# A change to a kernel

A Trainium2 kernel in Tile. Each change is traced through the code before it is run; then its result is given, and at the end why.

## The inputs

From the reference program:

~~~python
D_MODEL = 2048
BATCH = 1
SEQ = 512
DEPTH = 1
GRID_W = 64
R_HEADS = 16
R_HEAD_DIM = 64
R_WIDTH = R_HEADS * R_HEAD_DIM
DECAY_LORA = 64
ICLR_LORA = 64
A_Q_HEADS = 16
A_KV_HEADS = 4
A_HEAD_DIM = 64
A_GROUP = A_Q_HEADS // A_KV_HEADS
A_WIDTH = A_Q_HEADS * A_HEAD_DIM
A_KV_WIDTH = A_KV_HEADS * A_HEAD_DIM
AXIS_DIM = A_HEAD_DIM // 2
Q_BLOCK = 128
ROPE_THETA = 10000.0
N_BRANCHES = 2
NORM_EPS = 1e-6
GN_EPS = 64e-5
SHIFT_SIZES = (R_WIDTH, R_WIDTH, R_WIDTH, 2 * DECAY_LORA, 2 * ICLR_LORA)
SHIFT_WIDTH = 3 * R_WIDTH + 2 * DECAY_LORA + 2 * ICLR_LORA
REST_SIZES = (R_WIDTH, A_WIDTH, A_KV_WIDTH, A_KV_WIDTH, A_WIDTH, N_BRANCHES * D_MODEL)
D_IN = SHIFT_WIDTH + 2 * R_WIDTH // 2 * 1 + 2 * A_WIDTH + 2 * A_KV_WIDTH + N_BRANCHES * D_MODEL - R_WIDTH + R_WIDTH // 1 * 0
kernel_name = "hybrid_rwkv7_axial_gqa_gated_block"
_first_inputs = setup_inputs
_narrow_inputs = setup_inputs
~~~

The reference program's inputs, by name, type and shape:

~~~text
x: float32 [1, 512, 2048]
norm_g: float32 [1, 2048]
w_in: float32 [1, 2048, 11008]
shift_mu: float32 [1, 2, 3328]
w0: float32 [1, 2, 1024]
w_up: float32 [1, 2, 64, 1024]
a0: float32 [1, 2, 1024]
a_up: float32 [1, 2, 64, 1024]
k_k: float32 [1, 1024]
k_a: float32 [1, 1024]
r_k: float32 [1, 1024]
gn_w: float32 [1, 1024]
gn_b: float32 [1, 1024]
q_norm_g: float32 [1, 64]
k_norm_g: float32 [1, 64]
w_branch_rwkv: float32 [1, 1024, 2048]
w_branch_attn: float32 [1, 1024, 2048]
w_out: float32 [1, 2048, 2048]
final_norm_g: float32 [2048]
~~~

## The kernel

This version passes the check below.

~~~python
from contextlib import ExitStack, nullcontext
import numpy as np
import concourse.bass as bass
import concourse.tile as tile
from concourse import mybir
F32 = mybir.dt.float32
F32R = mybir.dt.float32r
AF = mybir.ActivationFunctionType
ALU = mybir.AluOpType
AX = mybir.AxisListType
PSUM = bass.MemoryType.PSUM
DRAM = bass.MemoryType.DRAM
T = 512
D = 2048
NKT = 16
C = 64
NC = T // C
NT = 8
NSTRIP = 86
HS = float(np.exp(-0.5))
NORM_EPS = 1e-6
GN_EPS = 64e-5
S_R, S_K, S_V, S_WD, S_AD, S_Z, S_Q, S_KA, S_VA, S_ZA, S_GR, S_GA = 0, 8, 16, 24, 25, 26, 34, 42, 44, 46, 54, 70
P_NG, P_MU0, P_MU1, P_W0, P_A0, P_KK, P_KA, P_RK, P_GW, P_GB, P_QG, P_KG = 0, 16, 42, 68, 84, 100, 108, 116, 124, 132, 140, 141
NPAR = 142
def constants():
    ident = np.eye(128, dtype=np.float32)
    s = np.arange(128)[:, None] % C
    t = np.arange(C)[None, :]
    mk = np.zeros((128, 2, 2, 2, C), np.float32)
    for d in range(2):
        strict = (t > s) if d == 0 else (t < s)
        incl = (t >= s) if d == 0 else (t <= s)
        mk[:, d, 0, 0], mk[:, d, 0, 1] = strict, incl
        mk[:, d, 1, 0], mk[:, d, 1, 1] = incl, strict
    reset = np.ones((128, T), np.float32)
    reset[:, ::C] = 0.0
    half = np.arange(128)[:, None] // C
    hs = (half == np.arange(2)[None, :]).astype(np.float32)
    blk = (half == np.arange(128)[None, :] // C).astype(np.float32)
    j = np.arange(32)[None, :]
    low = (np.arange(128)[:, None] % 32 > j).astype(np.float32)
    one = (np.arange(128)[:, None] % 32 == j).astype(np.float32)
    small = np.concatenate([ident, mk.reshape(128, 512), reset, hs, blk, low, one], axis=1)
    f32 = np.float32
    rows = T // 64
    row = np.repeat(np.arange(rows, dtype=f32), 64)
    col = np.tile(np.arange(64, dtype=f32), rows)
    freqs = (f32(10000.0) ** (-np.arange(0, 32, 2, dtype=f32) / f32(32))).astype(f32)
    ang = np.concatenate([row[:, None] * freqs, col[:, None] * freqs], axis=-1).astype(f32)
    cos, sin = np.cos(ang).astype(f32).T, np.sin(ang).astype(f32).T
    ch = (np.arange(128) % 64) // 2
    sign = np.where(np.arange(128) % 2 == 0, -1.0, 1.0).astype(f32)[:, None]
    rope = np.concatenate([cos[ch], sin[ch] * sign], axis=1)
    return np.ascontiguousarray(small), np.ascontiguousarray(rope)
K_ID, K_MK, K_RST, K_HS, K_BLK, K_LOW, K_ONE = 0, 128, 640, 1152, 1154, 1282, 1314
NCON = 1346
def layout(inputs):
    a = {n: np.asarray(v) for n, v in inputs.items()}
    cols = lambda v: v.reshape(-1, 128).T
    rep = lambda v: np.concatenate([v, v]).reshape(128, 1)
    mu = a["shift_mu"][0]
    par = np.concatenate([
        cols(a["norm_g"][0]), cols(mu[0]), cols(mu[1]),
        cols(a["w0"][0]), cols(a["a0"][0]),
        cols(a["k_k"][0]), cols(a["k_a"][0]), cols(a["r_k"][0]),
        cols(a["gn_w"][0]), cols(a["gn_b"][0]),
        rep(a["q_norm_g"][0]), rep(a["k_norm_g"][0])], axis=1)
    up = np.concatenate([a["w_up"][0], a["a_up"][0]])
    up = np.concatenate([up, up], axis=1)
    up = up.reshape(4, 128, NT, 128).transpose(2, 1, 0, 3)
    strips = lambda w, n: w.reshape(w.shape[0] // 128, 128, n, 128).transpose(2, 1, 0, 3)
    con, rope = constants()
    out = dict(
        x=a["x"][0], par=par, up=up,
        w_in=strips(a["w_in"][0], NSTRIP),
        wbr=strips(a["w_branch_rwkv"][0], 16),
        wba=strips(a["w_branch_attn"][0], 16),
        wo=a["w_out"][0].reshape(16, 128, 4, 512).transpose(2, 1, 0, 3),
        fg=np.broadcast_to(a["final_norm_g"][None], (128, D)),
        con=con, rope=rope)
    return {n: np.ascontiguousarray(v) for n, v in out.items()}
class Weave:
    UNIT = 650
    def __init__(self, dense):
        self.t = 0
        self.dense = dense
        self.tasks = []
        self.flags = {}
        self.seq = 0
    def flag(self, name, lag=0):
        self.flags[name] = self.t + lag
    def has(self, name):
        return name in self.flags and self.flags[name] <= self.t
    def add(self, prio, gen):
        self.tasks.append([prio, self.seq, self.t, None, gen])
        self.seq += 1
    def run(self, keep=False):
        while self.tasks or (not keep and not self.dense.empty()):
            ready = [k for k in self.tasks if k[2] <= self.t and (k[3] is None or self.has(k[3]))]
            if ready:
                k = min(ready)
                try:
                    cost, wait, need = next(k[4])
                    self.t += cost
                    k[2], k[3] = self.t + wait, need
                except StopIteration:
                    self.tasks.remove(k)
            elif self.dense.step(self):
                self.t += self.UNIT
            else:
                times = [k[2] for k in self.tasks if k[3] is None or k[3] in self.flags]
                times += [self.flags[k[3]] for k in self.tasks if k[3] in self.flags]
                times = [v for v in times if v > self.t]
                assert times, "stuck"
                self.t = min(times)
class Dense:
    AHEAD = 3
    def __init__(self, load, mult):
        self.load, self.mult = load, mult
        self.strips = []
        self.queue = []
        self.pending = None
    def add(self, spec, need=None):
        self.strips.append((need, spec))
    def empty(self):
        return not (self.strips or self.queue or self.pending)
    def _feed(self, weave):
        while len(self.queue) < self.AHEAD:
            if self.pending is None:
                for j, (need, spec) in enumerate(self.strips):
                    if need is None or weave.has(need):
                        del self.strips[j]
                        self.pending = [spec, 0]
                        if "pre" in spec:
                            spec["pre"]()
                        break
                else:
                    return
            spec, q = self.pending
            self.queue.append([spec, q, self.load(spec, q), 0])
            self.pending = [spec, q + 1] if q + 1 < spec["nq"] else None
    def step(self, weave):
        self._feed(weave)
        if not self.queue:
            return False
        part = self.queue[0]
        spec, q, w, j = part
        self.mult(spec, q, w, j)
        part[3] += 1
        if part[3] == 4:
            self.queue.pop(0)
            if q + 1 == spec["nq"]:
                spec["done"](spec["acc"])
                if "flag" in spec:
                    weave.flag(spec["flag"], 3000)
        return True
OPT = dict(manual=True, tls=True, sub="dve")
def context(nc):
    return tile.TileContext(nc, schedule_with_timeline_sim=OPT["tls"])
def emit(nc, tc, A, out, dbg=None):
    with (tc.manual_schedule(engines={mybir.EngineType.PE}) if OPT["manual"] else nullcontext()):
        emit_all(nc, tc, A, out, dbg)
def emit_all(nc, tc, A, out, dbg):
    ve, ac, po, pe, sp = nc.vector, nc.scalar, nc.gpsimd, nc.tensor, nc.sync
    def f(ap):
        return ap.bitcast(F32)
    def tap(name, ap):
        if dbg is not None and name in dbg:
            sp.dma_start(out=dbg[name], in_=ap)
    top = ExitStack()
    cp = top.enter_context(tc.tile_pool(name="cp", bufs=1))
    big = top.enter_context(tc.tile_pool(name="big", bufs=1))
    wp = top.enter_context(tc.tile_pool(name="wp", bufs=2))
    ps = top.enter_context(tc.tile_pool(name="ps", bufs=2, space=PSUM))
    dr = top.enter_context(tc.tile_pool(name="dr", bufs=1, space=DRAM))
    con = cp.tile([128, NCON], F32, name="con")
    par = cp.tile([128, NPAR], F32, name="par")
    ident = con[:, K_ID:K_ID + 128]
    mk = con[:, K_MK:K_MK + 512].rearrange("p (d e t) -> p d e t", d=2, e=2)
    rst = con[:, K_RST:K_RST + T]
    hs2 = con[:, K_HS:K_HS + 2]
    blk = cp.tile([128, 128], F32R, name="blk")
    der = cp.tile([128, 66], F32, name="der")
    mhalf = cp.tile([128, 16], F32, name="mhalf")
    c0 = der[:, 0:26]
    oka = der[:, 26:34]
    wah = der[:, 34:66]
    pc = lambda i: par[:, i:i + 1]
    ch = lambda ap: ap.rearrange("p (c t) -> p c t", t=C)
    lo_, hi_ = slice(0, 64), slice(64, 128)
    def rsqrt(dst, src, n):
        po.tensor_tensor(out=dst, in0=src, in1=mhalf[:, :n], op=ALU.pow)
    def split(dst_hi, dst_lo, src, eng=None):
        ac.copy(dst_hi, src)
        (eng or ve).tensor_tensor(out=dst_lo, in0=src, in1=f(dst_hi), op=ALU.subtract)
    fsp = dr.tile([NSTRIP - S_Z, 128, T], F32, name="fsp")
    osp = dr.tile([NT, 128, T], F32, name="osp")
    tsp = dr.tile([NT, 128, 4, T], F32, name="tsp")
    hh = big.tile([128, NKT, T], F32R, name="hh", tag="hi")
    hl = big.tile([128, NKT, T], F32R, name="hl", tag="lo")
    def load(spec, q):
        raw = wp.tile([128, 4, 128], F32, tag="raw", name="raw", bufs=4)
        sp.dma_start(out=raw, in_=spec["src"][:, q * 4:(q + 1) * 4, :])
        wh = wp.tile([128, 4, 128], F32R, tag="wh", name="wh", bufs=3)
        wl = wp.tile([128, 4, 128], F32R, tag="wl", name="wl", bufs=3)
        split(wh, wl, raw)
        return wh, wl
    def mult(spec, q, w, j):
        kt = q * 4 + j
        if kt == 0:
            spec["acc"] = ps.tile([128, T], F32, tag="acc", name="acc", bufs=2)
        acc, (xh, xl) = spec["acc"], spec["x"]
        last = kt == spec["nq"] * 4 - 1
        pe.matmul(acc, lhsT=w[0][:, j, :], rhs=xh[:, kt, :], start=(kt == 0), stop=False)
        pe.matmul(acc, lhsT=w[0][:, j, :], rhs=xl[:, kt, :], start=False, stop=False)
        pe.matmul(acc, lhsT=w[1][:, j, :], rhs=xh[:, kt, :], start=False, stop=last)
    dense = Dense(load, mult)
    W = Weave(dense)
    def strip(s, done, need=None, flag=None):
        spec = dict(src=A["w_in"][s], nq=4, x=(hh, hl), done=done)
        if flag:
            spec["flag"] = flag
        dense.add(spec, need)
    def shifted(acc, s, dst):
        ac.activation(dst, acc, AF.Copy, scale=c0[:, s:s + 1])
        ve.scalar_tensor_tensor(out=dst[:, 1:T], in0=acc[:, 0:T - 1], scalar=pc(P_MU0 + s), in1=dst[:, 1:T], op0=ALU.mult, op1=ALU.add)
        ve.scalar_tensor_tensor(out=dst[:, 0:T - 1], in0=acc[:, 1:T], scalar=pc(P_MU1 + s), in1=dst[:, 0:T - 1], op0=ALU.mult, op1=ALU.add)
    with tc.tile_pool(name="xp", bufs=1) as xp, tc.tile_pool(name="xps", bufs=3, space=PSUM) as xps:
        xt = []
        for tt in range(4):
            t_ = xp.tile([128, D], F32, name=f"x{tt}")
            sp.dma_start(out=t_, in_=A["x"][tt * 128:(tt + 1) * 128, :])
            xt.append(t_)
            if tt == 0:
                ac.dma_start(out=con, in_=A["con"])
                ac.dma_start(out=par, in_=A["par"])
        po.memset(mhalf, -0.5)
        ac.copy(blk, con[:, K_BLK:K_BLK + 128])
        ve.tensor_tensor(out=c0, in0=par[:, P_MU0:P_MU0 + 26], in1=par[:, P_MU1:P_MU1 + 26], op=ALU.add)
        ve.tensor_scalar(out=c0, in0=c0, scalar1=-1.0, scalar2=1.0, op0=ALU.mult, op1=ALU.add)
        ve.tensor_scalar(out=oka, in0=par[:, P_KA:P_KA + 8], scalar1=-1.0, scalar2=1.0, op0=ALU.mult, op1=ALU.add)
        ve.tensor_scalar(out=wah, in0=par[:, P_W0:P_W0 + 32], scalar1=0.5, scalar2=None, op0=ALU.mult)
        for tt in range(4):
            sq = xp.tile([128, D], F32, name="xsq", tag="xsq", bufs=1)
            ss = xp.tile([128, 2], F32, name=f"ss{tt}")
            ac.activation(sq, xt[tt], AF.Square, accum_out=ss[:, 0:1])
            ve.tensor_scalar(out=ss[:, 0:1], in0=ss[:, 0:1], scalar1=1.0 / D, scalar2=NORM_EPS, op0=ALU.mult, op1=ALU.add)
            rsqrt(ss[:, 1:2], ss[:, 0:1], 1)
            ve.tensor_scalar(out=xt[tt], in0=xt[tt], scalar1=ss[:, 1:2], scalar2=None, op0=ALU.mult)
        for kt in range(NKT):
            pt = xps.tile([128, T], F32, name="xT", tag="xT")
            for tt in range(4):
                pe.transpose(pt[:, tt * 128:(tt + 1) * 128], xt[tt][:, kt * 128:(kt + 1) * 128], ident)
            ac.activation(hh[:, kt, :], pt, AF.Copy, scale=pc(P_NG + kt))
            ve.scalar_tensor_tensor(out=hl[:, kt, :], in0=pt, scalar=pc(P_NG + kt), in1=f(hh[:, kt, :]), op0=ALU.mult, op1=ALU.subtract)
    ra = ExitStack()
    rw = ra.enter_context(tc.tile_pool(name="rw", bufs=1))
    pr_ = ra.enter_context(tc.tile_pool(name="psr", bufs=3, space=PSUM))
    def g_tile(nm):
        return pr_.tile([128, T], F32, tag="g", name=nm, bufs=3)
    def c_tile(nm):
        return pr_.tile([128, T], F32, tag="c", name=nm, bufs=3)
    AL = rw.tile([128, 2, NC, 2, 128], F32, name="AL")
    L2 = rw.tile([128, 2, NC, 2, 128], F32, name="L2")
    XP = rw.tile([128, 2, NC, 128], F32, name="XP")
    LQ = rw.tile([128, NC, 128], F32, name="LQ")
    po.memset(L2, 0.0)
    po.memset(XP, 0.0)
    po.memset(LQ, 0.0)
    L2b = L2.rearrange("p d c e (h t) -> p d c (e h) t", h=2)
    def temp(nm, dt=F32):
        return rw.tile([128, T], dt, name=nm, tag="e", bufs=4)
    st = rw.tile([128, 4, T], F32R, name="st", tag="bko")
    def lowrank_in(base, s):
        def done(acc):
            y = temp("lw")
            shifted(acc, s, y)
            if base == 0:
                ac.activation(y, y, AF.Tanh)
            for d in range(2):
                a0, b0 = (0, 64) if d == 0 else (64, 0)
                ac.copy(st[a0:a0 + 64, base + d], y[a0:a0 + 64])
                ve.tensor_tensor(out=st[b0:b0 + 64, base + d], in0=y[a0:a0 + 64], in1=f(st[a0:a0 + 64, base + d]), op=ALU.subtract)
        return done
    def lowrank():
        yield 0, 0, "ad"
        for i in range(NT):
            ur = rw.tile([128, 4, 128], F32, name="ur", tag="e", bufs=4)
            uh = rw.tile([128, 4, 128], F32R, name="uh", tag="e", bufs=4)
            ul = rw.tile([128, 4, 128], F32R, name="ul", tag="e", bufs=4)
            ac.dma_start(out=ur, in_=A["up"][i])
            split(uh, ul, ur)
            yield 0, 3000, None
            for j in range(4):
                pw = g_tile("pw")
                pe.matmul(pw, lhsT=uh[:, j, :], rhs=st[:, j], start=True, stop=False)
                pe.matmul(pw, lhsT=ul[:, j, :], rhs=st[:, j], start=False, stop=True)
                col = j * 8 + i
                la = temp("la0")
                ac.activation(la, pw, AF.Tanh, scale=0.5, bias=wah[:, col:col + 1])
                ac.dma_start(out=tsp[i, :, j], in_=la)
                yield 432, 600, None
            W.flag(f"low{i}", 3000)
        W.flag("low")
    rkv = {}
    def shift_strip(nm, i, s):
        def done(acc):
            dst = rw.tile([128, T], F32, name=nm, tag=nm)
            rkv[nm, i] = dst
            shifted(acc, s, dst)
        strip(s, done, need=None if i == 0 else f"B{i - 1}", flag=f"{nm}{i}")
    def filler(s):
        def done(acc):
            tg = wp.tile([128, T], F32, tag="tg", name="tg", bufs=2)
            if S_Q <= s < S_ZA:
                ac.copy(tg, acc)
            else:
                ac.activation(tg, acc, AF.Tanh, scale=0.5)
                if s < S_GR:
                    ve.scalar_tensor_tensor(out=tg, in0=tg, scalar=1.0, in1=acc, op0=ALU.add, op1=ALU.mult)
            ac.dma_start(out=fsp[s - S_Z], in_=tg)
        strip(s, done)
    fact = {}
    def stage_a(i):
        for nm in ("k", "r", "v"):
            yield 0, 0, f"{nm}{i}"
        yield 0, 0, f"low{i}"
        if i:
            yield 0, 0, f"B{i - 1}"
        k, r = rkv["k", i], rkv["r", i]
        la = rw.tile([128, 4, T], F32, name="la")
        sp.dma_start(out=la, in_=tsp[i])
        kk = rw.tile([128, T], F32, name="kk")
        sq = temp("sq")
        ac.activation(sq, k, AF.Square, scale=pc(P_KK + i))
        ac.activation(kk, k, AF.Copy, scale=pc(P_KK + i))
        yield 0, 1500, None
        pss = g_tile("pss")
        for tt in range(4):
            pe.matmul(pss[:, 2 * tt:2 * tt + 2], lhsT=sq[:, tt * 128:(tt + 1) * 128], rhs=hs2, start=True, stop=True)
        rs = rw.tile([128, 16], F32, name="rs")
        ve.tensor_scalar(out=rs[:, 0:8], in0=pss[:, 0:8], scalar1=1e-24, scalar2=None, op0=ALU.max)
        rsqrt(rs[:, 8:16], rs[:, 0:8], 8)
        rb = temp("rb").rearrange("p (t h c) -> p t h c", t=4, h=2)
        ve.tensor_copy(rb, rs[:, 8:16].rearrange("p (t h) -> p t h", h=2).unsqueeze(3).to_broadcast([128, 4, 2, C]))
        ve.tensor_scalar(out=la, in0=la, scalar1=0.5, scalar2=0.5, op0=ALU.mult, op1=ALU.add)
        yield 250, 4500, None
        prb = g_tile("prb")
        for tt in range(4):
            pe.transpose(prb[:, tt * 128:(tt + 1) * 128], rb[:, tt].rearrange("p h c -> p (h c)"), ident)
        ve.tensor_tensor(out=kk, in0=kk, in1=prb, op=ALU.mult)
        ks = rw.tile([128, T], F32, name="ks", bufs=2)
        dirs = []
        for d in range(2):
            sg, a = la[:, d], la[:, 2 + d]
            cs = rw.tile([128, T], F32, name=f"cs{d}")
            ve.tensor_tensor_scan(cs, rst, sg, 0.0, ALU.mult, ALU.add)
            if d == 0:
                po.tensor_tensor(out=sg, in0=cs, in1=sg, op=ALU.subtract)
                ci, ce = cs, sg
            else:
                ve.tensor_tensor(out=ch(cs), in0=ch(cs)[:, :, C - 1:C].to_broadcast([128, NC, C]), in1=ch(cs), op=ALU.subtract)
                po.tensor_tensor(out=sg, in0=cs, in1=sg, op=ALU.add)
                ci, ce = sg, cs
            ke = rw.tile([128, T], F32, name=f"ke{d}")
            ve.tensor_scalar(out=ke, in0=a, scalar1=pc(P_KA + i), scalar2=oka[:, i:i + 1], op0=ALU.mult, op1=ALU.add)
            po.tensor_tensor(out=ke, in0=ke, in1=k, op=ALU.mult)
            po.tensor_tensor(out=a, in0=a, in1=kk, op=ALU.mult)
            dirs.append((ci, ce, a, ke))
        po.tensor_tensor(out=ks, in0=dirs[0][3], in1=dirs[1][3], op=ALU.add)
        ve.scalar_tensor_tensor(out=ks, in0=r, scalar=pc(P_RK + i), in1=ks, op0=ALU.mult, op1=ALU.mult)
        fact[i] = (kk, ks, dirs)
        W.flag(f"A{i}", 6000)
        yield 428, 0, None
    def tile_task(i):
        yield 0, 0, f"A{i}"
        yield 0, 0, f"D{i - 1}" if i else "low"
        r, v = rkv["r", i], rkv["v", i]
        kk, ks, dirs = fact[i]
        BK = rw.tile([128, 2, NC, 128], F32, name="BK", tag="bko")
        PC = rw.tile([128, 2, NC], F32, name="PC")
        for d in range(2):
            ci, ce, b, ke = dirs[d]
            e = temp("e1")
            ac.activation(e, ce, AF.Exp, scale=-HS)
            for h0, eo, sl in ((0, 0, 0), (64, 1, 1)):
                ve.scalar_tensor_tensor(out=AL[h0:h0 + 64, d, :, eo, sl * C:(sl + 1) * C], in0=ch(kk)[h0:h0 + 64], scalar=-1.0,
                                        in1=ch(e)[h0:h0 + 64], op0=ALU.mult, op1=ALU.mult)
            e = temp("e2")
            ac.activation(e, ci, AF.Exp, scale=-HS)
            for h0, eo, sl in ((0, 0, 1), (64, 1, 0)):
                po.tensor_tensor(out=AL[h0:h0 + 64, d, :, eo, sl * C:(sl + 1) * C], in0=ch(r)[h0:h0 + 64], in1=ch(e)[h0:h0 + 64], op=ALU.mult)
            po.tensor_scalar(out=PC[:, d, :].unsqueeze(2), in0=ch(e)[:, :, C - 1:C] if d == 0 else ch(e)[:, :, 0:1],
                             scalar1=1.0, scalar2=0.0, op0=ALU.mult, op1=ALU.add)
            e = temp("e3")
            ac.activation(e, ci, AF.Exp, scale=HS)
            for src, s0 in ((b, 0), (ke, 1)):
                for h0 in (0, 64):
                    sl = s0 if h0 == 0 else 1 - s0
                    ve.tensor_tensor(out=BK[h0:h0 + 64, d, :, sl * C:(sl + 1) * C], in0=ch(src)[h0:h0 + 64], in1=ch(e)[h0:h0 + 64], op=ALU.mult)
        ch_, cl_ = temp("ch_", F32R), temp("cl_", F32R)
        split(ch_, cl_, ks, po)
        pv = g_tile("pv")
        for j in range(4):
            pe.transpose(pv[:, j * 128:(j + 1) * 128], v[:, j * 128:(j + 1) * 128], ident)
        VT = rw.tile([128, 4, 128], F32, name="VT")
        ac.copy(VT, pv.rearrange("p (j c) -> p j c", j=4))
        yield 428, 7500, None
        LB = rw.tile([128, 2, NC, C], F32, name="LB", tag="lb")
        for c in range(0, NC, 2):
            two = slice(c, c + 2)
            lr = []
            for eo in range(2):
                h0 = 64 * eo
                p_ = g_tile("lr").rearrange("p (d c t) -> p d c t", d=2, c=2)
                for d in range(2):
                    for j in range(2):
                        pe.matmul(p_[:, d, j, :], lhsT=BK[h0:h0 + 64, d, c + j, :], rhs=AL[h0:h0 + 64, d, c + j, eo, :], start=True, stop=True)
                lr.append(p_)
            m2 = lambda rows, eo, c0_, c1_: mk[rows, :, eo, c0_:c1_].unsqueeze(2).to_broadcast([64, 2, 2, c1_ - c0_])
            ac.copy(LB[lo_, :, two, :], lr[0][lo_, :, :, 0:C])
            ve.tensor_tensor(out=AL[hi_, :, two, 0, :], in0=lr[0][hi_], in1=m2(hi_, 0, 0, 128), op=ALU.mult)
            ve.tensor_tensor(out=L2[lo_, :, two, 0, C:128], in0=lr[0][lo_, :, :, C:128], in1=m2(lo_, 0, C, 128), op=ALU.mult)
            ac.copy(LB[hi_, :, two, :], lr[1][hi_, :, :, C:128])
            ve.tensor_tensor(out=AL[lo_, :, two, 1, :], in0=lr[1][lo_], in1=m2(lo_, 1, 0, 128), op=ALU.mult)
            ve.tensor_tensor(out=L2[hi_, :, two, 1, 0:C], in0=lr[1][hi_, :, :, 0:C], in1=m2(hi_, 1, 0, C), op=ALU.mult)
            yield 1720, 1000, None
        FT = rw.tile([128, 2, NC, 32], F32, name="FT")
        din = dr.tile([64, 32, 32], F32, name="din", bufs=2)
        dout = dr.tile([64, 32, 32], F32, name="dout", bufs=2)
        for q in range(4):
            b0 = (q % 2) * 32
            rows = slice(q * 32, q * 32 + 32)
            ve.transpose(FT[rows, 0], LB[rows, 0, :, b0:b0 + 32])
            ve.tensor_copy(FT[rows, 1], LB[rows, 1, :, b0:b0 + 32])
            sp.dma_start(out=din[q * 16:q * 16 + 16].rearrange("c s t -> s c t"), in_=FT[rows].rearrange("s d c t -> s (d c) t"))
        B = rw.tile([64, 32, 32], F32, name="B")
        sp.dma_start(out=B, in_=din)
        for q in range(4):
            rows = slice(q * 32, q * 32 + 32)
            ob, e0 = 32 - (q % 2) * 32, (q // 2) * 64
            ve.tensor_copy(LQ[rows, :, e0 + ob:e0 + ob + 32], LB[rows, q % 2, :, ob:ob + 32])
        tm = rw.tile([64, 256], F32, name="tm")
        se = ve if OPT["sub"] == "dve" else po
        for s in range(1, 31):
            n = 31 - s
            tv = tm[:, :n * s].rearrange("p (a b) -> p a b", b=s)
            se.tensor_tensor(out=tv, in0=B[:, s + 1:32, s:s + 1].to_broadcast([64, n, s]), in1=B[:, s:s + 1, 0:s].to_broadcast([64, n, s]), op=ALU.mult)
            se.tensor_tensor(out=B[:, s + 1:32, 0:s], in0=B[:, s + 1:32, 0:s], in1=tv, op=ALU.add)
        sp.dma_start(out=dout, in_=B)
        RR = rw.tile([128, 2, 2, NC, 32], F32, name="RR", tag="lb")
        Rs, RT = RR[:, 0], RR[:, 1]
        for q in range(4):
            rows = slice(q * 32, q * 32 + 32)
            sp.dma_start(out=Rs[rows].rearrange("s d c t -> s (d c) t"), in_=dout[q * 16:q * 16 + 16].rearrange("c s t -> s c t"))
        wide = lambda ap: ap.unsqueeze(1).to_broadcast([128, 2 * NC, 32])
        Rf = Rs.rearrange("p d c t -> p (d c) t")
        ve.tensor_tensor(out=Rf, in0=Rf, in1=wide(con[:, K_LOW:K_LOW + 32]), op=ALU.mult)
        ve.tensor_tensor(out=Rf, in0=Rf, in1=wide(con[:, K_ONE:K_ONE + 32]), op=ALU.add)
        ve.transpose(RT.rearrange("p d c t -> p (d c t)"), Rs.rearrange("p d c t -> p (d c t)"))
        XA = rw.tile([128, NC, 32], F32, name="XA")
        XB = rw.tile([128, NC, 32], F32, name="XB")
        X, XT = (Rs, RT), (RT, Rs)
        for q in range(4):
            rows = slice(q * 32, q * 32 + 32)
            ve.tensor_copy(XA[rows], X[q % 2][rows, q % 2])
        for q in range(4):
            rows = slice(q * 32, q * 32 + 32)
            ve.tensor_copy(XB[rows], XT[1 - q % 2][rows, 1 - q % 2])
            for d in range(2):
                ac.copy(XP[rows, d, :, q * 32:(q + 1) * 32], XT[d][rows, d])
        for d in range(2):
            for g in range(2):
                tb = g_tile("tb").rearrange("p (c h t) -> p c h t", c=4, h=2)
                for j in range(4):
                    pe.transpose(tb[:, j].rearrange("p h t -> p (h t)"), BK[:, d, 4 * g + j, :], ident)
                ac.copy(L2b[:, d, 4 * g:4 * g + 4, 0:4:3, :], tb)
                yield 428, 700, None
        pcf = g_tile("pcf")
        pe.matmul(pcf, lhsT=blk, rhs=ch_, start=True, stop=False)
        pe.matmul(pcf, lhsT=blk, rhs=cl_, start=False, stop=True)
        ve.tensor_tensor(out=ks, in0=pcf, in1=v, op=ALU.mult)
        W.flag(f"B{i}")
        yield 432, OPT.get("subwait", 34000), None
        pq = g_tile("pq").rearrange("p (c t) -> p c t", t=32)
        for c in range(NC):
            pe.matmul(pq[:, c, :], lhsT=LQ[:, c, :], rhs=XA[:, c, :], start=True, stop=True)
        for q in range(4):
            rows = slice(q * 32, q * 32 + 32)
            o0 = (q // 2) * 64 + 32 - (q % 2) * 32
            ac.copy(LQ[rows, :, o0:o0 + 32], pq[rows, 0:NC, :])
        yield 450, 1700, None
        px = g_tile("px").rearrange("p (c t) -> p c t", t=32)
        for c in range(NC):
            pe.matmul(px[:, c, :], lhsT=LQ[:, c, :], rhs=XB[:, c, :], start=True, stop=True)
        for q in range(4):
            rows = slice(q * 32, q * 32 + 32)
            o0 = (q // 2) * 64 + 32 - (q % 2) * 32
            ac.copy(XP[rows, q % 2, :, o0:o0 + 32], px[rows, 0:NC, :])
        yield 450, 0, None
        O = rw.tile([128, 2, 2 * NC, C], F32, name="O", tag="bko")
        SV = None
        for n in range(NC):
            cc = (n, NC - 1 - n)
            both = slice(n, 2 * NC - n, 2 * NC - 1 - 2 * n)
            if SV is None:
                SV = rw.tile([128, 2, 2, 2, C], F32, name="SV", bufs=2)
                po.memset(SV[0:64, :, 0, 0, :], 0.0)
                po.memset(SV[64:128, :, 1, 0, :], 0.0)
            for d in range(2):
                rv = (cc[d] % 2) * 64
                for eo, v0 in ((0, 64), (1, 0)):
                    src = VT[rv:rv + 64, cc[d] // 2, eo * C:(eo + 1) * C]
                    po.tensor_scalar(out=SV[v0:v0 + 64, d, eo], in0=src.unsqueeze(1).to_broadcast([64, 2, C]),
                                     scalar1=1.0, scalar2=0.0, op0=ALU.mult, op1=ALU.add)
            pa = c_tile("pa").rearrange("p (d e x) -> p d e x", d=2, e=4)
            for d in range(2):
                for eo in range(2):
                    pe.matmul(pa[:, d, eo, :], lhsT=AL[:, d, cc[d], eo, :], rhs=SV[:, d, eo, 0, :], start=True, stop=True)
            a0s = rw.tile([128, 2, C], F32, name="a0s", bufs=2)
            ac.copy(a0s[0:64], pa[0:64, :, 0, :])
            ac.copy(a0s[64:128], pa[64:128, :, 1, :])
            ac.copy(O[64:128, 0, both, :], pa[64:128, :, 0, :])
            ac.copy(O[0:64, 0, both, :], pa[0:64, :, 1, :])
            sd = rw.tile([128, 2, 2, C], F32, name="sd", bufs=2)
            if n < NC - 1:
                for d in range(2):
                    for eo in range(2):
                        h = slice(64 * eo, 64 * eo + 64)
                        po.tensor_scalar(out=sd[h, d, eo, :], in0=SV[h, d, eo, 0, :], scalar1=PC[h, d, cc[d]:cc[d] + 1], scalar2=0.0, op0=ALU.mult, op1=ALU.add)
            yield 450, 500, None
            pu = c_tile("pu").rearrange("p (d x) -> p d x", d=8)
            for d in range(2):
                pe.matmul(pu[:, d, :], lhsT=XP[:, d, cc[d], :], rhs=a0s[:, d, :], start=True, stop=True)
            ac.copy(SV[0:64, :, 0, 1, :], pu[0:64, 0:2, :])
            ac.copy(SV[64:128, :, 1, 1, :], pu[64:128, 0:2, :])
            yield 225, 500, None
            px2 = c_tile("px2").rearrange("p (d e x) -> p d e x", d=2, e=4)
            for d in range(2):
                for eo in range(2):
                    pe.matmul(px2[:, d, eo, :], lhsT=L2[:, d, cc[d], eo, :], rhs=SV[:, d, eo, 1, :], start=True, stop=True)
            if n < NC - 1:
                SN = rw.tile([128, 2, 2, 2, C], F32, name="SV", bufs=2)
                for d in range(2):
                    for eo in range(2):
                        h = slice(64 * eo, 64 * eo + 64)
                        ve.scalar_tensor_tensor(out=SN[h, d, eo, 0, :], in0=px2[h, d, eo, :], scalar=PC[h, d, cc[d]:cc[d] + 1], in1=sd[h, d, eo, :], op0=ALU.mult, op1=ALU.add)
                SV = SN
            ac.copy(O[64:128, 1, both, :], px2[64:128, :, 0, :])
            ac.copy(O[0:64, 1, both, :], px2[0:64, :, 1, :])
            if n < NC - 1:
                yield 450, 950, None
        ve.tensor_tensor(out=O[:, 0], in0=O[:, 0], in1=O[:, 1], op=ALU.add)
        ow = ch(temp("ow"))
        ve.tensor_tensor(out=ow, in0=O[:, 0, 0:NC, :], in1=O[:, 0, NC:2 * NC, :], op=ALU.add)
        W.flag(f"D{i}")
        W.add(2, stage_e(i, ow, ks))
        yield 450, 0, None
    def stage_e(i, ow, ks):
        s8 = rw.tile([128, 32], F32, name="s8")
        ve.tensor_reduce(out=s8[:, 0:8], in_=ow, axis=AX.X, op=ALU.add)
        ve.tensor_scalar(out=s8[:, 8:16], in0=s8[:, 0:8], scalar1=-1.0 / C, scalar2=None, op0=ALU.mult)
        ve.tensor_tensor(out=ow, in0=ow, in1=s8[:, 8:16].unsqueeze(2).to_broadcast([128, NC, C]), op=ALU.add)
        os_ = ch(temp("os_"))
        ac.activation(os_, ow, AF.Square)
        ve.tensor_reduce(out=s8[:, 16:24], in_=os_, axis=AX.X, op=ALU.add)
        ve.tensor_scalar(out=s8[:, 16:24], in0=s8[:, 16:24], scalar1=1.0 / C, scalar2=GN_EPS, op0=ALU.mult, op1=ALU.add)
        rsqrt(s8[:, 24:32], s8[:, 16:24], 8)
        ve.tensor_tensor(out=ow, in0=ow, in1=s8[:, 24:32].unsqueeze(2).to_broadcast([128, NC, C]), op=ALU.mult)
        gc = temp("gc")
        yield 0, 8500, None
        for g in range(2):
            pg = g_tile("pg").rearrange("p (c e t) -> p c e t", c=4, e=2)
            for j in range(4):
                pe.transpose(pg[0:64, j].rearrange("p e t -> p (e t)"), ow[:, 4 * g + j, :], ident)
            for eo, h0 in ((1, 0), (0, 64)):
                ac.copy(ch(gc)[h0:h0 + 64, 4 * g:4 * g + 4, :], pg[0:64, :, eo, :])
            yield 428, 0, None
        sz = rw.tile([128, T], F32, name="sz", tag="sz")
        sp.dma_start(out=sz, in_=fsp[i])
        ve.scalar_tensor_tensor(out=gc, in0=gc, scalar=pc(P_GW + i), in1=ks, op0=ALU.mult, op1=ALU.add)
        ve.scalar_tensor_tensor(out=gc, in0=gc, scalar=pc(P_GB + i), in1=sz, op0=ALU.add, op1=ALU.mult)
        po.dma_start(out=osp[i], in_=gc)
        tap(f"og{i}", gc)
    strip(S_WD, lowrank_in(0, S_WD), flag="wd")
    strip(S_AD, lowrank_in(2, S_AD), flag="ad")
    for i in range(NT):
        for nm, s in (("k", S_K), ("r", S_R), ("v", S_V)):
            shift_strip(nm, i, s + i)
    for s in [S_Z + j for j in range(8)] + [S_KA, S_KA + 1, S_VA, S_VA + 1] + [S_Q + j for j in range(8)] + [S_ZA + j for j in range(8)] + [S_GR + j for j in range(32)]:
        filler(s)
    W.add(4, lowrank())
    for i in range(NT):
        W.add(3, stage_a(i))
        W.add(0, tile_task(i))
    W.run(keep=True)
    ra.close()
    oap = top.enter_context(tc.tile_pool(name="oap", bufs=1))
    oah = oap.tile([128, NT, T], F32R, name="oah")
    oal = oap.tile([128, NT, T], F32R, name="oal")
    aa = ExitStack()
    at = aa.enter_context(tc.tile_pool(name="at", bufs=1))
    pa_ = aa.enter_context(tc.tile_pool(name="psa", bufs=2, space=PSUM))
    rope = at.tile([128, 2, T], F32, name="rope")
    sp.dma_start(out=rope, in_=A["rope"].rearrange("p (u t) -> p u t", u=2))
    KH = at.tile([128, 4, T], F32R, name="KH")
    KL = at.tile([128, 4, T], F32R, name="KL")
    VS = at.tile([128, 4, 4, 2, C], F32R, name="VS")
    swap = [j ^ 1 for j in range(32)]
    def p_tile(nm, tag):
        return pa_.tile([128, T], F32, tag=tag, name=nm, bufs=2)
    def reload(s):
        t_ = at.tile([128, T], F32, name="re", tag="re", bufs=4)
        sp.dma_start(out=t_, in_=fsp[s - S_Z])
        return t_
    def head_square(x):
        sq = at.tile([128, T], F32, name="hsq", tag="hsq", bufs=2)
        ac.activation(sq, x, AF.Square)
        return sq
    def head_rsqrt(sq, nm):
        pss = p_tile("hss", "pt")
        for tt in range(4):
            pe.matmul(pss[:, 2 * tt:2 * tt + 2], lhsT=sq[:, tt * 128:(tt + 1) * 128], rhs=hs2, start=True, stop=True)
        rs = at.tile([128, 16], F32, name=nm, bufs=2)
        ve.tensor_scalar(out=rs[:, 0:8], in0=pss[:, 0:8], scalar1=1.0 / C, scalar2=NORM_EPS, op0=ALU.mult, op1=ALU.add)
        rsqrt(rs[:, 8:16], rs[:, 0:8], 8)
        return rs[:, 8:16]
    def rotate(x):
        sw = at.tile([128, T], F32, name="sw", tag="sw", bufs=2)
        ve.stream_shuffle(sw, x, swap)
        po.tensor_tensor(out=sw, in0=sw, in1=rope[:, 1], op=ALU.mult)
        ve.tensor_tensor(out=x, in0=x, in1=rope[:, 0], op=ALU.mult)
        ve.tensor_tensor(out=x, in0=x, in1=sw, op=ALU.add)
    def k_task(j):
        acc = reload(S_KA + j)
        sq = head_square(acc)
        kx = at.tile([128, T], F32, name="kx", tag="qx", bufs=2)
        ac.activation(kx, acc, AF.Copy, scale=pc(P_KG))
        yield 0, 3500, None
        rs = head_rsqrt(sq, "krs")
        rb = at.tile([128, 4, 2, C], F32, name="krb", tag="hsq", bufs=2)
        ve.tensor_copy(rb, rs.rearrange("p (t h) -> p t h", h=2).unsqueeze(3).to_broadcast([128, 4, 2, C]))
        yield 250, 4000, None
        prb = p_tile("kprb", "pt")
        for tt in range(4):
            pe.transpose(prb[:, tt * 128:(tt + 1) * 128], rb[:, tt].rearrange("p h c -> p (h c)"), ident)
        ve.tensor_tensor(out=kx, in0=kx, in1=prb, op=ALU.mult)
        rotate(kx)
        for e in range(2):
            h, n, m = 2 * j + e, slice(64 * e, 64 * e + 64), slice(64 - 64 * e, 128 - 64 * e)
            ac.copy(KH[n, h], kx[n])
            ac.copy(KH[m, h], kx[n])
            ve.tensor_tensor(out=KL[n, h], in0=kx[n], in1=f(KH[n, h]), op=ALU.subtract)
            ve.tensor_tensor(out=KL[m, h], in0=kx[n], in1=f(KH[n, h]), op=ALU.subtract)
        W.flag(f"K{j}", 6000)
        yield 428, 0, None
    def v_task(j):
        vx = reload(S_VA + j)
        yield 0, 3500, None
        pv = p_tile("avT", "pt")
        for kt in range(4):
            pe.transpose(pv[:, kt * 128:(kt + 1) * 128], vx[:, kt * 128:(kt + 1) * 128], ident)
        pv = pv.rearrange("p (k h c) -> p h k c", k=4, h=2)
        for e in range(2):
            ac.copy(VS[:, 2 * j + e, :, 0, :], pv[:, e])
            ve.tensor_tensor(out=VS[:, 2 * j + e, :, 1, :], in0=pv[:, e], in1=f(VS[:, 2 * j + e, :, 0, :]), op=ALU.subtract)
        yield 428, 0, None
    Qs, heads = {}, {}
    def q_task(i):
        yield 0, 0, f"U{8 * (i - 1) - 1}" if i >= 2 else "KV"
        acc = reload(S_Q + i)
        sq = head_square(acc)
        qx = at.tile([128, T], F32, name="qx", tag="qx", bufs=2)
        ac.activation(qx, acc, AF.Copy, scale=pc(P_QG))
        rotate(qx)
        QQ = []
        for e in range(2):
            n, m = slice(64 * e, 64 * e + 64), slice(64 - 64 * e, 128 - 64 * e)
            Q = at.tile([128, T], F32R, name="Q", bufs=4)
            ac.copy(Q[n], qx[n])
            ve.tensor_tensor(out=Q[m], in0=qx[n], in1=f(Q[n]), op=ALU.subtract)
            QQ.append(Q)
        yield 0, 3500, None
        rs = head_rsqrt(sq, "qrs")
        qs = at.tile([128, 16], F32, name="qs", bufs=2)
        ve.tensor_scalar(out=qs[:, 0:8], in0=rs, scalar1=C ** -0.5, scalar2=None, op0=ALU.mult)
        ve.tensor_scalar(out=qs[:, 8:16], in0=rs, scalar1=-(C ** -0.5), scalar2=None, op0=ALU.mult)
        Qs[i] = (QQ, qs, at.tile([128, T], F32, name="oa", bufs=2))
        W.flag(f"Q{i}", 5000)
        yield 250, 0, None
    def unit(u):
        i, e, tt = u // 8, u // 4 % 2, u % 4
        kv = (2 * i + e) // 4
        yield 0, 0, f"Q{i}"
        yield 0, 0, f"K{kv // 2}"
        if u >= 3:
            yield 0, 0, f"U{u - 3}"
        QQ, qs, oa = Qs[i]
        Q = QQ[e]
        n = slice(64 * e, 64 * e + 64)
        tok = slice(tt * 128, (tt + 1) * 128)
        sc = p_tile("sc", "sc")
        pe.matmul(sc, lhsT=Q[:, tok], rhs=KH[:, kv], start=True, stop=False)
        pe.matmul(sc, lhsT=Q[:, tok], rhs=KL[:, kv], start=False, stop=True)
        st_ = at.tile([128, 4], F32, name="st_", bufs=4)
        ve.tensor_reduce(out=st_[:, 0:1], in_=sc, axis=AX.X, op=ALU.max)
        ve.tensor_tensor(out=st_[:, 1:2], in0=st_[:, 0:1], in1=qs[:, 8 + 2 * tt + e:9 + 2 * tt + e], op=ALU.mult)
        pr = at.tile([128, T], F32, name="pr", bufs=3)
        ac.activation(pr, sc, AF.Exp, scale=qs[:, 2 * tt + e:2 * tt + e + 1], bias=st_[:, 1:2], accum_out=st_[:, 2:3])
        ve.reciprocal(st_[:, 3:4], st_[:, 2:3])
        ve.tensor_scalar(out=pr, in0=pr, scalar1=st_[:, 3:4], scalar2=None, op0=ALU.mult)
        yield 432, 2600, None
        pt = p_tile("pT", "pt")
        for kt in range(4):
            pe.transpose(pt[:, kt * 128:(kt + 1) * 128], pr[:, kt * 128:(kt + 1) * 128], ident)
        ph = at.tile([128, T], F32R, name="ph", bufs=2)
        pl = at.tile([128, T], F32R, name="pl", bufs=2)
        split(ph, pl, pt)
        yield 428, 1300, None
        if tt == 0:
            heads[i, e] = p_tile("po", "po")
        pout = heads[i, e]
        for w_, p_ in ((0, ph), (1, pl)):
            for kt in range(4):
                pe.matmul(pout[:, tok], lhsT=VS[:, kv, kt].rearrange("p u c -> p (u c)"), rhs=p_[:, kt * 128:(kt + 1) * 128],
                          start=(w_ == 0 and kt == 0), stop=(w_ == 1 and kt == 3))
        if tt == 3:
            ov = at.tile([64, T], F32, name="ov", bufs=1)
            ac.copy(ov, pout[64:128])
            ve.tensor_tensor(out=oa[n], in0=pout[0:64], in1=ov, op=ALU.add)
            if e == 1:
                sz = reload(S_ZA + i)
                po.tensor_tensor(out=oa, in0=oa, in1=sz, op=ALU.mult)
                split(oah[:, i], oal[:, i], oa)
                tap(f"oa{i}", oa)
                if i == NT - 1:
                    W.flag("oa", 6000)
        W.flag(f"U{u}")
        yield 432, 0, None
    def kv_task():
        for j in range(2):
            yield from k_task(j)
            yield from v_task(j)
        W.flag("KV")
    W.add(0, kv_task())
    for i in range(NT):
        W.add(3, q_task(i))
    for u in range(64):
        W.add(10 + u, unit(u))
    W.run(keep=True)
    aa.close()
    br = aa.enter_context(tc.tile_pool(name="br", bufs=1))
    oq = br.tile([128, 2 * NT, T], F32R, name="oq")
    sa = br.tile([128, NKT, T], F32, name="sa")
    for i in range(NT):
        og = br.tile([128, T], F32, name="og", bufs=2)
        po.dma_start(out=og, in_=osp[i])
        split(oq[:, i], oq[:, NT + i], og, po)
    mm, gates = [], {}
    def share(d, src, x, s, last):
        def pre():
            t_ = br.tile([128, T], F32, name="tgm", bufs=3)
            po.dma_start(out=t_, in_=fsp[s - S_Z + d])
            gates[s, d] = t_
        def done(acc):
            tg = gates[s, d]
            if last and not mm:
                mm.append(big.tile([128, NKT, T], F32R, name="mh", tag="hi"))
                mm.append(big.tile([128, NKT, T], F32R, name="ml", tag="lo"))
            if not last:
                ve.scalar_tensor_tensor(out=sa[:, d], in0=tg, scalar=1.0, in1=acc, op0=ALU.add, op1=ALU.mult)
            else:
                ve.scalar_tensor_tensor(out=tg, in0=tg, scalar=1.0, in1=acc, op0=ALU.add, op1=ALU.mult)
                po.tensor_tensor(out=tg, in0=tg, in1=sa[:, d], op=ALU.add)
                split(mm[0][:, d], mm[1][:, d], tg)
                tap(f"m{d}", tg)
        dense.add(dict(src=src[d], nq=2, x=x, done=done, pre=pre))
    for d in range(NKT):
        share(d, A["wba"], (oah, oal), S_GA, False)
    for d in range(NKT):
        share(d, A["wbr"], (oq[:, 0:NT], oq[:, NT:2 * NT]), S_GR, True)
    W.run()
    aa.close()
    mh, ml = mm
    with tc.tile_pool(name="fo", bufs=1) as fo, tc.tile_pool(name="psf", bufs=6, space=PSUM) as pf:
        fg = fo.tile([128, D], F32, name="fg")
        sp.dma_start(out=fg, in_=A["fg"])
        res = [fo.tile([128, D], F32, name=f"res{tt}") for tt in range(4)]
        sqs = fo.tile([128, 4, 8], F32, name="sqs")
        for tt in range(4):
            sp.dma_start(out=res[tt], in_=A["x"][tt * 128:(tt + 1) * 128, :])
        for e in range(4):
            new = lambda: pf.tile([128, T], F32, tag="of", name="of", bufs=6)
            old = lambda: ps.tile([128, T], F32, tag="acc", name="acc", bufs=2)
            accs = [new(), new(), new(), new()] if e % 2 == 0 else [new(), new(), old(), old()]
            for dt in range(NKT):
                raw = wp.tile([128, 4, 128], F32, name="raw", tag="raw", bufs=4)
                rawf = raw.rearrange("p a b -> p (a b)")
                sp.dma_start(out=rawf, in_=A["wo"][e, :, dt, :])
                wh = wp.tile([128, 4, 128], F32R, tag="wh", name="wh", bufs=3)
                wl = wp.tile([128, 4, 128], F32R, tag="wl", name="wl", bufs=3)
                split(wh, wl, raw)
                whf, wlf = wh.rearrange("p a b -> p (a b)"), wl.rearrange("p a b -> p (a b)")
                for tt in range(4):
                    tok = slice(tt * 128, (tt + 1) * 128)
                    pe.matmul(accs[tt], lhsT=mh[:, dt, tok], rhs=whf, start=(dt == 0), stop=False)
                    pe.matmul(accs[tt], lhsT=mh[:, dt, tok], rhs=wlf, start=False, stop=False)
                    pe.matmul(accs[tt], lhsT=ml[:, dt, tok], rhs=whf, start=False, stop=(dt == NKT - 1))
            for tt in range(4):
                part = res[tt][:, e * 512:(e + 1) * 512]
                ve.scalar_tensor_tensor(out=part, in0=accs[tt], scalar=0.25, in1=part, op0=ALU.mult, op1=ALU.add)
                jk = fo.tile([128, T], F32, name="junk", bufs=2)
                ac.activation(jk, part, AF.Square, accum_out=sqs[:, tt, e:e + 1])
        for tt in range(4):
            s_ = sqs[:, tt]
            ve.tensor_reduce(out=s_[:, 4:5], in_=s_[:, 0:4], axis=AX.X, op=ALU.add)
            ve.tensor_scalar(out=s_[:, 5:6], in0=s_[:, 4:5], scalar1=1.0 / D, scalar2=NORM_EPS, op0=ALU.mult, op1=ALU.add)
            rsqrt(s_[:, 6:7], s_[:, 5:6], 1)
            ve.scalar_tensor_tensor(out=res[tt], in0=res[tt], scalar=s_[:, 6:7], in1=fg, op0=ALU.mult, op1=ALU.mult)
            sp.dma_start(out=out[tt * 128:(tt + 1) * 128, :], in_=res[tt])
    top.close()
def kernel(**inputs):
    import concourse.bacc as bacc
    from concourse.bass_utils import run_bass_kernel_spmd
    arrays = layout(inputs)
    nc = bacc.Bacc("TRN2", target_bir_lowering=False, num_devices=1)
    feed, A = {}, {}
    for n, v in arrays.items():
        feed[f"in_{n}_dram"] = v
        A[n] = nc.dram_tensor(f"in_{n}_dram", v.shape, mybir.dt.from_np(v.dtype), kind="ExternalInput").ap()
    out = nc.dram_tensor("out_0_dram", (T, D), F32, kind="ExternalOutput").ap()
    with context(nc) as tc:
        emit(nc, tc, A, out)
    r = run_bass_kernel_spmd(nc, [feed], core_ids=[0])
    return r.results[0]["out_0_dram"].reshape(1, T, D)
~~~

## The check

Each version is built for the chip and then run in the instruction-level simulator with its race detector on. The run must end, and the outputs must be finite and agree with the reference within bounds. A version can fail by a data race, a semaphore race, a deadlock, NaN or inf, wrong values, a read of memory that it has not written, or a refusal by the build. The simulator fills memory that was never written with NaN and refuses most reads of bytes that still belong to an earlier tile. Tile gives a tile its slot at its first write; tiles of one tag take their slots in the order in which the code first writes them, while other ready work may be reordered; a deadlock over slots is found when the kernel is built.

## Change 1, to the kernel above

~~~diff
--- before.py
+++ after.py
@@ -328,7 +328,7 @@
         yield 0, 0, f"low{i}"
         if i:
             yield 0, 0, f"B{i - 1}"
-        k, r = rkv["k", i], rkv["r", i]
+        k, r, v = rkv["k", i], rkv["r", i], rkv["v", i]
         la = rw.tile([128, 4, T], F32, name="la")
         sp.dma_start(out=la, in_=tsp[i])
         kk = rw.tile([128, T], F32, name="kk")
@@ -352,9 +352,11 @@
         ve.tensor_tensor(out=kk, in0=kk, in1=prb, op=ALU.mult)
         ks = rw.tile([128, T], F32, name="ks", bufs=2)
         dirs = []
+        BK = rw.tile([128, 2, NC, 128], F32, name="BK", tag="bko")
+        PC = rw.tile([128, 2, NC], F32, name="PC", bufs=2)
         for d in range(2):
             sg, a = la[:, d], la[:, 2 + d]
-            cs = rw.tile([128, T], F32, name=f"cs{d}")
+            cs = temp("cs0") if d == 0 else rw.tile([128, T], F32, name="cs1")
             ve.tensor_tensor_scan(cs, rst, sg, 0.0, ALU.mult, ALU.add)
             if d == 0:
                 po.tensor_tensor(out=sg, in0=cs, in1=sg, op=ALU.subtract)
@@ -363,50 +365,39 @@
                 ve.tensor_tensor(out=ch(cs), in0=ch(cs)[:, :, C - 1:C].to_broadcast([128, NC, C]), in1=ch(cs), op=ALU.subtract)
                 po.tensor_tensor(out=sg, in0=cs, in1=sg, op=ALU.add)
                 ci, ce = sg, cs
-            ke = rw.tile([128, T], F32, name=f"ke{d}")
+            ke = ks if d == 0 else temp("ke1")
             ve.tensor_scalar(out=ke, in0=a, scalar1=pc(P_KA + i), scalar2=oka[:, i:i + 1], op0=ALU.mult, op1=ALU.add)
             po.tensor_tensor(out=ke, in0=ke, in1=k, op=ALU.mult)
             po.tensor_tensor(out=a, in0=a, in1=kk, op=ALU.mult)
-            dirs.append((ci, ce, a, ke))
-        po.tensor_tensor(out=ks, in0=dirs[0][3], in1=dirs[1][3], op=ALU.add)
+            e2 = rw.tile([128, T], F32, name=f"e2{d}")
+            ac.activation(e2, ci, AF.Exp, scale=-HS)
+            ac.activation(ci, ci, AF.Exp, scale=HS)
+            ac.activation(ce, ce, AF.Exp, scale=-HS)
+            po.tensor_scalar(out=PC[:, d, :].unsqueeze(2), in0=ch(e2)[:, :, C - 1:C] if d == 0 else ch(e2)[:, :, 0:1],
+                             scalar1=1.0, scalar2=0.0, op0=ALU.mult, op1=ALU.add)
+            for src, s0 in ((a, 0), (ke, 1)):
+                for h0 in (0, 64):
+                    sl = s0 if h0 == 0 else 1 - s0
+                    ve.tensor_tensor(out=BK[h0:h0 + 64, d, :, sl * C:(sl + 1) * C], in0=ch(src)[h0:h0 + 64], in1=ch(ci)[h0:h0 + 64], op=ALU.mult)
+            dirs.append((ce, e2))
+        po.tensor_tensor(out=ks, in0=ks, in1=ke, op=ALU.add)
         ve.scalar_tensor_tensor(out=ks, in0=r, scalar=pc(P_RK + i), in1=ks, op0=ALU.mult, op1=ALU.mult)
-        fact[i] = (kk, ks, dirs)
+        fact[i] = (kk, ks, dirs, BK, PC)
         W.flag(f"A{i}", 6000)
         yield 428, 0, None
     def tile_task(i):
         yield 0, 0, f"A{i}"
         yield 0, 0, f"D{i - 1}" if i else "low"
         r, v = rkv["r", i], rkv["v", i]
-        kk, ks, dirs = fact[i]
-        BK = rw.tile([128, 2, NC, 128], F32, name="BK", tag="bko")
-        PC = rw.tile([128, 2, NC], F32, name="PC")
+        kk, ks, dirs, BK, PC = fact[i]
         for d in range(2):
-            ci, ce, b, ke = dirs[d]
-            e = temp("e1")
-            ac.activation(e, ce, AF.Exp, scale=-HS)
+            e1, e2 = dirs[d]
             for h0, eo, sl in ((0, 0, 0), (64, 1, 1)):
                 ve.scalar_tensor_tensor(out=AL[h0:h0 + 64, d, :, eo, sl * C:(sl + 1) * C], in0=ch(kk)[h0:h0 + 64], scalar=-1.0,
-                                        in1=ch(e)[h0:h0 + 64], op0=ALU.mult, op1=ALU.mult)
-            e = temp("e2")
-            ac.activation(e, ci, AF.Exp, scale=-HS)
+                                        in1=ch(e1)[h0:h0 + 64], op0=ALU.mult, op1=ALU.mult)
             for h0, eo, sl in ((0, 0, 1), (64, 1, 0)):
-                po.tensor_tensor(out=AL[h0:h0 + 64, d, :, eo, sl * C:(sl + 1) * C], in0=ch(r)[h0:h0 + 64], in1=ch(e)[h0:h0 + 64], op=ALU.mult)
-            po.tensor_scalar(out=PC[:, d, :].unsqueeze(2), in0=ch(e)[:, :, C - 1:C] if d == 0 else ch(e)[:, :, 0:1],
-                             scalar1=1.0, scalar2=0.0, op0=ALU.mult, op1=ALU.add)
-            e = temp("e3")
-            ac.activation(e, ci, AF.Exp, scale=HS)
-            for src, s0 in ((b, 0), (ke, 1)):
-                for h0 in (0, 64):
-                    sl = s0 if h0 == 0 else 1 - s0
-                    ve.tensor_tensor(out=BK[h0:h0 + 64, d, :, sl * C:(sl + 1) * C], in0=ch(src)[h0:h0 + 64], in1=ch(e)[h0:h0 + 64], op=ALU.mult)
-        ch_, cl_ = temp("ch_", F32R), temp("cl_", F32R)
-        split(ch_, cl_, ks, po)
-        pv = g_tile("pv")
-        for j in range(4):
-            pe.transpose(pv[:, j * 128:(j + 1) * 128], v[:, j * 128:(j + 1) * 128], ident)
-        VT = rw.tile([128, 4, 128], F32, name="VT")
-        ac.copy(VT, pv.rearrange("p (j c) -> p j c", j=4))
-        yield 428, 7500, None
+                (po if d else ve).tensor_tensor(out=AL[h0:h0 + 64, d, :, eo, sl * C:(sl + 1) * C], in0=ch(r)[h0:h0 + 64], in1=ch(e2)[h0:h0 + 64], op=ALU.mult)
+        yield 0, OPT.get('fwait',6000), None
         LB = rw.tile([128, 2, NC, C], F32, name="LB", tag="lb")
         for c in range(0, NC, 2):
             two = slice(c, c + 2)
@@ -426,7 +417,14 @@
             ve.tensor_tensor(out=AL[lo_, :, two, 1, :], in0=lr[1][lo_], in1=m2(lo_, 1, 0, 128), op=ALU.mult)
             ve.tensor_tensor(out=L2[hi_, :, two, 1, 0:C], in0=lr[1][hi_, :, :, 0:C], in1=m2(hi_, 1, 0, C), op=ALU.mult)
             yield 1720, 1000, None
-        FT = rw.tile([128, 2, NC, 32], F32, name="FT")
+        pv = g_tile("pv")
+        for j in range(4):
+            pe.transpose(pv[:, j * 128:(j + 1) * 128], v[:, j * 128:(j + 1) * 128], ident)
+        VT = rw.tile([128, 4, 128], F32, name="VT", bufs=1)
+        ac.copy(VT, pv.rearrange("p (j c) -> p j c", j=4))
+        ch_, cl_ = temp("ch_", F32R), temp("cl_", F32R)
+        split(ch_, cl_, ks, po)
+        FT = rw.tile([128, 2, NC, 32], F32, name="FT", tag="ft")
         din = dr.tile([64, 32, 32], F32, name="din", bufs=2)
         dout = dr.tile([64, 32, 32], F32, name="dout", bufs=2)
         for q in range(4):
@@ -459,8 +457,8 @@
         ve.tensor_tensor(out=Rf, in0=Rf, in1=wide(con[:, K_LOW:K_LOW + 32]), op=ALU.mult)
         ve.tensor_tensor(out=Rf, in0=Rf, in1=wide(con[:, K_ONE:K_ONE + 32]), op=ALU.add)
         ve.transpose(RT.rearrange("p d c t -> p (d c t)"), Rs.rearrange("p d c t -> p (d c t)"))
-        XA = rw.tile([128, NC, 32], F32, name="XA")
-        XB = rw.tile([128, NC, 32], F32, name="XB")
+        XX = rw.tile([128, 2, NC, 32], F32, name="XX", tag="ft")
+        XA, XB = XX[:, 0], XX[:, 1]
         X, XT = (Rs, RT), (RT, Rs)
         for q in range(4):
             rows = slice(q * 32, q * 32 + 32)
@@ -499,7 +497,7 @@
             o0 = (q // 2) * 64 + 32 - (q % 2) * 32
             ac.copy(XP[rows, q % 2, :, o0:o0 + 32], px[rows, 0:NC, :])
         yield 450, 0, None
-        O = rw.tile([128, 2, 2 * NC, C], F32, name="O", tag="bko")
+        O = rw.tile([128, 2, 2 * NC, C], F32, name="O", tag="lb")
         SV = None
         for n in range(NC):
             cc = (n, NC - 1 - n)
~~~

### Trace

1. The hunks, in order.
- stage_a also binds `v`.
- `BK` (tag "bko", one slot) and `PC` (now bufs=2) move from tile_task to stage_a; `cs0` joins tag "e" (4 slots).
- `ke0` becomes `ks`, and `ke1` becomes a temp in "e". New tiles `e20`/`e21`; exps are taken in place on `ci` and `ce`; the BK and PC writes sit here. `fact` carries BK and PC.
- tile_task loses its exps, BK and PC; the AL writes stay, with those for d=0 on the vector engine.
- `pv`, `VT`, `ch_`, `cl_` move after the LB loop; the wait becomes 6000.
- `FT` takes tag "ft", and `XX` (holding XA and XB) shares it.
- `O` moves from "bko" to "lb".

2. Space in bytes per partition.
- cp: 5384+568+512+264+64 = 6792. big: 65536. wp: 8192+6144+6144+4096 = 24576.
- rw: AL 16384, L2 16384, XP 8192, LQ 4096, e 8192, bko 8192, k/r/v 6144, la 8192, kk 2048, rs 64, ks 4096, cs1 2048, e2 4096, PC 128, VT 2048, lb 8192, ft 2048, B 4096, tm 1024, SV 4096, a0s 1024, sd 2048, s8 128, sz 2048. Sum 115008.
- Total 211912, against about 208 KiB. The growth is: three removed 2048-byte tiles, two added, lb +4096, ft −2048, PC +64, so net +64. It fits by about 900.

3. Operand values and legality. For d=0, `ci` is cs0 and `ce` is la[:,0]. `e2` reads `ci` before `ac.activation(ci, ci, ...)`. PC reads the same end columns of `e2` as before. For d=1, `ci` is la[:,1] and `ce` is cs1. ks holds ke0, and `ks + ke` adds ke1 after the loop. All new operands are in SBUF, so GpSimd is legal. The values match the old code.

4. Lifetime of "ft". FT's last reads are the din DMAs, before XX's first write in code. XX is read by the pq and px matmuls, before the next FT. No cycle there. "lb" goes LB, RR, O: RR's last reads are the copies into XP and XB, before O. This closes too.

5. Question: may BK take "bko" in stage_a(0)? The earlier holder is `st = rw.tile([128, 4, T], F32R, name="st", tag="bko")`. Its last readers are the matmuls with `rhs=st[:, j]`, as in `pe.matmul(pw, lhsT=uh[:, j, :], rhs=st[:, j], ...)`, for all eight i of lowrank. The old BK came after `yield 0, 0, f"D{i - 1}" if i else "low"`, hence after all of them. stage_a(0) waits only for k0, r0, v0 and `low0`. The order of emission has to be computed.

6. Weave times. Dense steps cost 650 and a strip takes 16. ad finishes in step 32, which starts at 20150, so flag ad = 23150; the clock passes it at 23400 with 36 steps done. A lowrank round has a 3000 wait (5 steps, 3250) and four times 432+650, in all 7578 with 9 steps. Round 0 begins at 23400 and sets low0 to 33978. Round 4 begins at 53712 with 72 steps done. v0 is strip 5, finished in step 80, which falls after j=2 of round 4, at 59558; flag v0 = 62558.

7. Round 5 begins at 61290. Two dense steps bring the clock to 62590, where stage_a(0) emits its first part and waits until 64090. At 64540 it emits `pss` and `rb`, costs 250, and waits until 69290. Round 5's four j follow, ending at 69118, where lowrank begins round 6 and emits `ur`, `uh`, `ul` through `split`. One dense step brings 69768. stage_a(0) has priority 3 against 4 and is ready, so it emits its last part: cs0, BK, ke1 and the rest. Round 6's four groups of matmuls and all of round 7 are emitted later.

8. Does that alone deadlock? BK's first write is `ve.tensor_tensor(out=BK[...], in0=ch(src)..., in1=ch(ci)...)`. It needs the slot of `st`, whose release depends on every reader, including rounds 6 and 7. PE is in manual order, but PE's next instructions after `prb` are lowrank or dense matmuls and none of them needs BK. If lowrank could finish, BK would merely be late. The remaining resource is tag "e".

9. Slots of "e" at that point, in order of first write: ur6, uh6, ul6, cs0, ke1, la0(6,0), and so on. ur6 ends with the split. uh6 and ul6 live until the four j groups of round 6 are done. cs0 is read by the BK writes of d=0 through `ci`, so it cannot be released before BK exists. ke1 is read by the BK writes of d=1, so it is held likewise. ke1's own first write needs only la and a slot, and it precedes la0 in the tag's order. That is four of four slots: uh6, ul6, cs0, ke1.

10. Can round 6 still drain? la0(6,0) has no slot, so `ac.activation(la, pw, ...)` cannot read pw0. The g tag has three slots: pw0, pw1, pw2 fill them. pw3 needs pw0 released, which needs la0(6,0). Without pw3, uh6 and ul6 are never freed. The cycle closes: la0(6,0) → slot of uh6/ul6 → pw3 → pw0 → la0(6,0), or → slot of cs0/ke1 → BK → st → the round 6 matmuls.

11. Is the result sensitive to round 6's details? Suppose round 6 drained. Round 7 needs `ur`, `uh`, `ul` together, since `split` subtracts uh from ur into ul. cs0 and ke1 hold two slots, ur7 and uh7 take the other two, and ul7 has none. ur7 stays live until ul7 is written. The matmuls of round 7 read st, so st is held, BK is held back, and cs0 and ke1 are held. Reordering of other ready work does not help, as the first writes in one tag keep code order.

12. Remaining places. For i ≥ 1 stage_a waits for B{i−1}, emitted after BK's last reader (the `tb` transposes), so "bko" passes on cleanly. la of i+1 overwrites `ce` for d=0 only after the AL writes of tile i, emitted earlier. VT, ch_ and cl_ are written before the VT reads in the chain and the `pcf` matmuls. No race or unwritten read is found.

13. Weighing. Space, values and the later tiles hold. The fault is that BK in stage_a(0) claims the single slot of `st` about two lowrank rounds too early while cs0 and ke1 pin two of the four "e" slots. The cycle is found in slot allocation at build, before anything runs. The forecast is a deadlock.

Verdict before the run: it deadlocks (chance of passing: 4 in 100).

### Result

The version deadlocked.

~~~text
DeadlockException: Deadlock detected!
Tile la_1838 (needed by I-1839, InstDMACopy from kernel.py::333) is waiting for a slot of tag 'la' (without tag= or offset=, a tile's tag is its name) of pool 'rw' (bufs=1); all of that tag's slots are held by la_833.
Tile la0_977 (needed by I-978, InstActivation from kernel.py::301) is waiting for a slot of tag 'e' of pool 'rw' (bufs=4); all of that tag's slots are held by cs0_925, ke1_944, uh_908, ul_909.
Tile pw_1012 (needed by I-1013, InstMatmult from kernel.py::297) is waiting for a slot of tag 'g' of pool 'psr' (bufs=3); all of that tag's slots are held by pw_974, pw_983, pw_996.
Tile BK_923 (needed by I-936, InstTensorTensor from kernel.py::381) is waiting for a slot of tag 'bko' of pool 'rw' (bufs=1); all of that tag's slots are held by st_254.
Tile wh_1035 (needed by I-1037, InstTensorCopy from kernel.py::195) is waiting for a slot of tag 'wh' (without tag= or offset=, a tile's tag is its name) of pool 'wp' (bufs=3); all of that tag's slots are held by wh_1004, wh_891, wh_964.
Tile raw_1142 (needed by I-1143, InstDMACopy from kernel.py::204) is waiting for a slot of tag 'raw' (without tag= or offset=, a tile's tag is its name) of pool 'wp' (bufs=4); all of that tag's slots are held by raw_1033, raw_1063, raw_1101, raw_1123.
If the tiles on a line above must be live at the same time, raise bufs= for their tag or give some of them another tag.
  line 831, in kernel: with context(nc) as tc:
~~~

## Trying a fix

Steps 9 and 10 found this cycle: la0_977 faces cs0_925, ke1_944, uh_908 and ul_909; pw_1012 faces pw_974, pw_983 and pw_996; BK_923 waits on st_254. stage_a(0) must start after lowrank's last read of st, before taking any "e" slot.

~~~diff
--- before.py
+++ after.py
@@ -326,5 +326,5 @@
         for nm in ("k", "r", "v"):
             yield 0, 0, f"{nm}{i}"
-        yield 0, 0, f"low{i}"
+        yield 0, 0, f"low{i}" if i else "low"
         if i:
             yield 0, 0, f"B{i - 1}"
~~~

The flag low is set after round 7, so every matmul on st and every la0 precedes sq, cs0 and BK in code order. The "e" slots drain and st is released. Later tiles still wait for B{i-1}. Space stays at 211912 bytes, and stage_e's ow and gc with ch_ and cl_ make four "e" slots. The remaining risk is an ordering fault in a later tile that the build never reached. Chance of passing: 88 in 100.

The patched version passed the check.

The run confirms that the order passes; the patched version was not run on a chip. The patch cures the fault for the check, with more order than needed. "`stage_a(0)` must start after" is too strong: of its tiles, only `BK` shares `st`'s slot, and by slot count a wait just before `cs0` would serve too. Tile 0 gives up overlapping its `sq`, `pss` and `rb` with `lowrank`'s later rounds.

## Why change 1 failed

A tile whose tag has one slot gets it only when every reader of the earlier holder is done, so those readers must not depend on slots that other tiles keep while they wait for it. "The check" gives the first-write rule, and the message lists the holders. Before the change `BK` was written in `tile_task(0)`, after "low", when every reader of `st` had been emitted.

On a chip. The build stops while the instructions are being ordered, so no program exists and nothing reaches a chip.

The trace in hindsight. Steps 5 to 10 decided it, and the cycle of step 10 is the one that the build reported.

False in its "only", step 9: "ke1's own first write needs only la and a slot". It also reads `pc(P_KA + i)` and `oka[:, i:i + 1]`, which are ready early, so the four-slot count stands.

Step 12's opening, that "bko" passes on cleanly for later tiles, is borne out by the patched version, which keeps `BK` in `stage_a` there. Step 2's total is not contradicted: the patch changes no tile's size, and the patched version was built and passed.

To carry over. When a tile's first write moves to an earlier task, list every tile that shares its tag and check whether the new task's waits still cover all the readers of the earlier ones. Where they do not, count the temps that stay live until that write and ask whether those readers can still get the slots they need.
